# A change to a kernel

A Trainium2 kernel in raw Bass. Each change is traced through the code before it is run; then its result is given, and at the end why.

## The inputs

From the reference program:

~~~python
D_MODEL = 1024
BATCH = 1
SEQ = 128
DEPTH = 4
DEC_BATCH = 1
DEC_SEQ = 512
PAST_LEN = 128
GRID_W = 64
N_MIXERS = 3
N_ATTN_LAYERS = (DEPTH + 2) // 3
N_RWKV_LAYERS = (DEPTH + 1) // 3
N_POOL_LAYERS = DEPTH // 3
MLA_HEADS = 16
Q_LORA_RANK = 384
KV_LORA_RANK = 256
QK_NOPE_DIM = 64
QK_ROPE_DIM = 32
V_HEAD_DIM = 64
ROPE_THETA = 10000.0
Q_BLOCK = 128
RWKV_HEAD = 64
RWKV_HEADS = D_MODEL // RWKV_HEAD
DECAY_LORA = 64
AAA_LORA = 64
GATE_LORA = 128
RWKV_GN_EPS = 64e-5
POOL_WINDOWS = (2, 4, 8, 16)
POOL_GROUP = D_MODEL // len(POOL_WINDOWS)
D_FF = -(-8 * D_MODEL // (3 * 256)) * 256
ALPHA = (2 * DEPTH) ** 0.25
BETA = (8 * DEPTH) ** -0.25
LN_EPS = 1e-5
RMS_EPS = 1e-6
kernel_name = 'hybrid_mla_rwkv7_pool_diffusion_step'
~~~

The reference program's inputs, by name, type and shape:

~~~text
x_prompt: float32 [1, 128, 1024]
x_sample: float32 [1, 512, 1024]
cache_ckv: float32 [1, 2, 128, 256]
cache_kpe: float32 [1, 2, 128, 32]
state_wkv: float32 [1, 1, 2, 16, 64, 64]
c: float32 [1, 1024]
c_ctx: float32 [1024]
ada_w: float32 [4, 1024, 6144]
ada_b: float32 [4, 6144]
ln_g: float32 [4, 2, 1024]
ln_b: float32 [4, 2, 1024]
ffn_wg: float32 [4, 1024, 2816]
ffn_wu: float32 [4, 1024, 2816]
ffn_wd: float32 [4, 2816, 1024]
mla_wq_a: float32 [2, 1024, 384]
mla_q_norm: float32 [2, 384]
mla_wq_b: float32 [2, 384, 1536]
mla_wkv_a: float32 [2, 1024, 288]
mla_kv_norm: float32 [2, 256]
mla_wkv_b: float32 [2, 256, 2048]
mla_wo: float32 [2, 1024, 1024]
rwkv_mu: float32 [1, 6, 1024]
rwkv_wr: float32 [1, 1024, 1024]
rwkv_wk: float32 [1, 1024, 1024]
rwkv_wv: float32 [1, 1024, 1024]
rwkv_w0: float32 [1, 2, 1024]
rwkv_w1: float32 [1, 2, 1024, 64]
rwkv_w2: float32 [1, 2, 64, 1024]
rwkv_a0: float32 [1, 2, 1024]
rwkv_a1: float32 [1, 2, 1024, 64]
rwkv_a2: float32 [1, 2, 64, 1024]
rwkv_g1: float32 [1, 1024, 128]
rwkv_g2: float32 [1, 128, 1024]
rwkv_k_k: float32 [1, 1024]
rwkv_k_a: float32 [1, 1024]
rwkv_r_k: float32 [1, 16, 64]
rwkv_lnx_g: float32 [1, 1024]
rwkv_lnx_b: float32 [1, 1024]
rwkv_wo: float32 [1, 1024, 1024]
pool_w: float32 [1, 4, 256, 256]
pool_scale: float32 [1, 1024]
~~~

## The kernel

This version passes the check below. Parts that the changes do not touch are left out, as marked.

~~~python
from collections import namedtuple
from contextlib import ExitStack
import numpy as np
import concourse.bass as bass
from concourse import mybir
F32 = mybir.dt.float32
F32R = mybir.dt.float32r
U32 = mybir.dt.uint32
ALU = mybir.AluOpType
ACT = mybir.ActivationFunctionType
AX = mybir.AxisListType
P = 128
D = 1024
KD = D // P
TS, TP = 512, 128
T = TS + TP
HT = T // 2
DEPTH = 4
PAST = 128
GRID_W = 64
HEADS = 16
QR, KVR = 384, 256
NOPE, ROPE, VD = 64, 32, 64
FF = 2816
NF = FF // P
# ... lines 26 to 34 left out
CH = 8
RAW, RS = 3, 4
MIXER = [i % 3 for i in range(DEPTH)]
# ... lines 38 to 54 stand in the diff
CK = 64
NC = T // CK
# ... lines 57 to 67 left out
C_MLA_IN, C_MLA_V, C_MLA_HEADS, C_OUT = 6, 2, HEADS // 2, KD
C_RWKV_LORA, C_RWKV_UP, C_RWKV_RKV = 3, 5, 24
C_POOL = 2
HEADS_AT = C_MLA_IN + C_MLA_V
HEADS_AHEAD = 2
# ... lines 73 to 75 left out
LAYER_BASE = [0]
for _l in range(DEPTH):
    LAYER_BASE.append(LAYER_BASE[-1] + C_MIX[MIXER[_l]] + C_FFN)
NCHUNK = LAYER_BASE[-1]
# ... lines 80 to 100 left out
def unit_source(L, h):
    owed = OWED if L == 0 else 0
# ... lines 103 to 120 left out
MLA_IN = (3, 4, 5, 0, 1, 2)
# ... lines 122 to 167 left out
        self.tile, self.loop, self.owed = 0, None, False
# ... lines 169 to 187 left out
def build(nc, a, o):
    ctx = ExitStack()
    with ctx:
# ... lines 191 to 199 left out
        mods = [sb(f"mod{i}", [P, 48, 2]) for i in range(2)]
# ... lines 201 to 203 left out
        sc_c = sb("silu_c", [P, KD, 2])
# ... lines 205 to 208 left out
        ps = ctx.enter_context(nc.psum_tensor("ps", [P, 8, 512], F32))
# ... lines 210 to 212 left out
        pick = sb("pick", [P, 32])
        lnp = C("lnp").rearrange("p (l s g k) -> p l s g k", l=DEPTH, s=2, g=2)
        adab = C("adab").rearrange("p (l n) -> p l n", l=DEPTH)
# ... lines 216 to 222 left out
        w_land = [sem(f"w_land{i}") for i in range(RAW)]
        w_split = sem("w_split")
        w_hi_done = sem("w_hi_done")
        w_used = sem("w_used")
        w_part = [sem(f"w_part{i}") for i in range(RAW)]
        chain_dve, chain_act, chain_pool = sem("chain_dve"), sem("chain_act"), sem("chain_pool")
        stage_end = sem("stage_end")
        s_init, s_const, s_x = sem("s_init"), sem("s_const"), sem("s_x")
        ada_land = [sem(f"ada_land{i}") for i in range(ADA_SLOTS)]
        unit_land = [sem(f"unit_land{i}") for i in range(2)]
        unit_used, unit_red, unit_sum = sem("unit_used"), sem("unit_red"), sem("unit_sum")
# ... lines 234 to 237 left out
        def scope(fill):
            m = M()
            with ExitStack() as st:
                fill(m, lambda n, s, dt=F32: sb(n, s, dt, st))
            return m
        def f_ada(m, g):
# ... lines 244 to 254 stand in the diff
                m.acc = g(f"f_acc{L}", [P, 2, 512])
            return f
        def f_ln(t):
            def f(m, g):
                g(f"ln_gap{t}", [P, (KD if t % 2 else 2 * KD) * T])
                m.X, m.S = g(f"ln_X{t}", [P, 3, T]), g(f"ln_S{t}", [P, 5, T])
                m.diag = [m.X[:, n, :] for n in range(2)]
            return f
        def f_mla(L):
            def f(m, g):
# ... lines 265 to 282 left out
                m.diag = g(f"m_diag{L}", [P, BLOCKS, P])
                m.neg = g(f"m_neg{L}", [P, 2])
# ... lines 285 to 290 stand in the diff
            m.hset = [(g(f"r_hhi{i}", [P, KD, T], F32R), g(f"r_hlo{i}", [P, KD, T], F32R)) for i in range(2)]
            m.t32 = g("r_t32", [P, 2, T])
# ... lines 293 to 295 left out
        def f_rwb(m, g):
# ... lines 297 to 300 left out
            flat = lambda t: t.rearrange("p a t -> p (a t)").rearrange("p (c a t) -> p c a t", c=NC, a=2)
# ... lines 302 to 348 left out
        def f_pool(m, g):
            m.hhi, m.hlo = g("p_hhi", [P, KD, T], F32R), g("p_hlo", [P, KD, T], F32R)
            m.t32 = g("p_t32", [P, 2, T])
# ... lines 352 to 354 left out
            m.b = g("p_b", [P, 2, T + 64])
            m.cnt = g("p_cnt", [P, 4, T])
# ... lines 357 to 363 stand in the diff
        m_rwa, m_rwc, m_pool = scope(f_rwa), scope(f_rwc), scope(f_pool)
        r_d = nc.dram_tensor("r_scratch", (KD, P, T), F32, kind="Internal").ap()
# ... lines 366 to 386 left out
        q_mla = dict(zip(m_mla, uses("mla", dict(
# ... lines 388 to 404 left out
        def _(sp):
# ... lines 406 to 411 left out
            def stream(first, last):
                n = first
                while n < last:
                    loops = (last - n) // RAW
                    if n >= RAW and n % RAW == 0 and loops > 1:
                        with sp.Fori(0, loops) as i:
                            for u in range(RAW):
                                chunk(u, n, a["w"][i * RAW + (n + u)], i * RAW + (n + u - RAW + 1))
                        n += loops * RAW
                    else:
                        chunk(n % RAW, n, a["w"][n], n - RAW + 1 if n >= RAW else None)
                        n += 1
            def pieces(first, order, n0=0, n1=None):
                for n, runs in enumerate(order[n0:n1], first + n0):
                    if n >= RAW:
                        sp.wait_ge(w_split, n - RAW + 1)
                    k = 0
                    for c, k0, count in runs:
                        sp.dma_start(raw[:, n % RAW, k * P:(k + count) * P], a["w"][first + c][:, k0 * P:(k0 + count) * P]
                                     ).then_inc(w_part[n % RAW] if k else w_land[n % RAW], 16)
                        k += count
            def heads(L):
# ... lines 434 to 450 left out
                def values(j):
# ... lines 452 to 457 left out
                    for h in range(2):
                        n0 = j * P + 64 * h
                        sp.dma_start(m.v[b][HALF[h], :, :], v_d.rearrange("c (f t) n -> t (c f) n", f=2)[:, :, n0:n0 + CK]).then_inc(q.ldv, 16)
# ... lines 461 to 485 left out
                def inverses_in(j):
# ... lines 487 to 489 left out
                    if j >= 1:
                        sp.wait_ge(q.emptied, FILL["X", j - 1])
# ... lines 492 to 508 left out
                sp.dma_start(m.low[0:4 * UNITS, :, :],
                             a["pmask"][0:B, 1, 0:B].unsqueeze(0).to_broadcast([4 * UNITS, B, B])).then_inc(q.const, 16)
                pieces(first, order, len(order) - 1)
                for i in spans():
# ... lines 513 to 537 left out
                    if i == -2:
                        receptances(1)
                        stream(first + len(order), first + len(order) + RAW)
                    if 0 <= i + 1 < PAIRS:
# ... lines 542 to 562 stand in the diff
                else:
                    stream(LAYER_BASE[L], LAYER_BASE[L + 1])
        @block.gpsimd
        def _(pool):
            def split(raw_slot, slot, land, used, n1):
# ... lines 568 to 571 left out
                pool.wait_ge(w_hi_done, n1)
# ... lines 573 to 577 left out
            def stream(first, last):
                for n in range(first, last):
                    split(n % RAW, n % RS, 16 * (n // RAW + 1), n - RS + 1 if n >= RS else None, n + 1)
            def heads():
# ... lines 582 to 623 left out
                def centre(j):
                    pool.wait_ge(q.tmu, j + 1)
                    tt(m.ys[:, :, :], m.ys[:, :, :], m.mu[:, :].unsqueeze(2).to_broadcast(CC), ALU.subtract).then_inc(q.cen, 1)
# ... lines 627 to 654 left out
                tt(v[:, :, :], v[:, :, :], m.bon[FINAL % 4][:, :].unsqueeze(2).to_broadcast(CC), ALU.mult).then_inc(q.vb, 1)
            def attention(L):
                m, q = m_mla[L], q_mla[L]
                chunk = LAYER_BASE[L] + HEADS_AT + HEADS_AHEAD
# ... lines 659 to 662 left out
                def diagonal(j, u):
                    pool.wait_ge(q.rec, q.at.rec + 5 * j + u // 2 + 1)
                    if j:
# ... lines 666 to 671 stand in the diff
                    for u in range(BLOCKS):
                        diagonal(j, u)
                lo_part(HEADS // 2 - 1)
            mixed = MIXER.index(1)
            heads_at = LAYER_BASE[mixed] + C_RWKV_LORA + C_RWKV_UP + C_RWKV_RKV
            stream(0, HEADS_AT + HEADS_AHEAD)
            attention(0)
            stream(HEADS_AT + HEADS_AHEAD + HEADS // 2, LAYER_BASE[mixed])
            landed, order = [0] * RAW, rwkv_chunks()
            def rwkv_pieces(n0, n1):
                for n, runs in enumerate(order[n0:n1], LAYER_BASE[mixed] + n0):
                    if len(runs) > 1:
                        landed[n % RAW] += 16 * (len(runs) - 1)
                        pool.wait_ge(w_part[n % RAW], landed[n % RAW])
# ... lines 686 to 698 left out
        def _(pe):
# ... lines 700 to 702 left out
            def panel(KT, hi, lo, b, ready=None, between=None):
                for kt in range(KT):
# ... lines 705 to 710 left out
                    for w, r in ((wh, hi(kt)), (wl, hi(kt)), (wh, lo(kt))):
                        for h in range(2):
                            last = mm(ps[:, 2 * b + h, 0:HT], w, r[:, h * HT:(h + 1) * HT],
# ... lines 714 to 717 left out
            def ada():
                m = m_ada
                def turned_rows(cb):
# ... lines 721 to 727 stand in the diff
                        unit = 2 * cb + kh
                        pe.wait_ge(ada_lo, unit + 1)
                        hi, lo = m.hi[unit % ADA_SPLITS], m.lo[unit % ADA_SPLITS]
                        for n, r in enumerate((hi, lo)):
                            for k in range(4):
                                last = mm(ps[0:4, 4 + cb % 2, :], sc_hl[:, 4 * kh + k, :], r[:, k, :],
                                          start=kh == 0 and n == 0 and k == 0, stop=kh == 1 and n == 1 and k == 3)
# ... lines 735 to 742 stand in the diff
                chunks = [W.next(CH) for _ in pairs]
                ends = []
                both, last_pass = [(p, n) for p in range(len(pairs)) for n in range(2)], [(p, 2) for p in range(len(pairs))]
                for kt in range(KT):
# ... lines 747 to 750 left out
                    for p, n in both + last_pass if kt == 0 else [(p, n) for p in range(len(pairs)) for n in range(3)]:
# ... lines 752 to 755 left out
                        for h in range(2):
                            last = mm(ps[:, 2 * b + h, 0:HT], w, r[:, h * HT:(h + 1) * HT],
                                      start=kt == 0 and n == 0, stop=kt == KT - 1 and n == 2)
                            W.first(last)
                            if p and kt == KD - 1 and n == 0 and h == 0:
                                last.then_inc(w_used, 1)
# ... lines 762 to 771 stand in the diff
                selected(m_ffn[L].part, ADA_UNITS // 2).then_inc(unit_sum, 1)
            def shift_sums(t, upd, at):
                q = q_ln[t]
                pe.wait_ge(upd, at + 1)
                for h in range(2):
                    last = mm(ps[:, 6 + h, 0:HT], ones, x[:, 0, h * HT:(h + 1) * HT], start=True, stop=True)
# ... lines 778 to 783 left out
            def totals(t, upd, at):
                m, q = m_ln[t], q_ln[t]
                pe.wait_ge(q.sh, q.at.sh + KD - 2)
                pe.wait_ge(q.acc, q.at.acc + 1)
                turned(t, m.S[:, 0, :], 2)
                pe.wait_ge(q.acc, q.at.acc + 2)
                turned(t, m.S[:, 1, :], 3)
                pe.wait_ge(upd, at + KD)
# ... lines 792 to 799 left out
            def spread(t):
                m, q = m_ln[t], q_ln[t]
                for n in range(2):
                    pe.wait_ge(q.diag, q.at.diag + n + 1)
                    for h in range(2):
                        last = mm(ps[:, 6 - 2 * n + h, 0:HT], ones, m.diag[n][:, h * HT:(h + 1) * HT], start=True, stop=True)
                    last.then_inc(q.bc, 1)
                if t < 2 * DEPTH - 1:
                    run_on(0)
            def ffn(L):
                m, q = m_ffn[L], q_ffn[L]
                f0, dn = 0, 0
                for nf in FHALF:
                    for u in range(nf):
                        f = f0 + u
                        if f0 and u < 2:
                            pe.wait_ge(q.upd, q.at.upd + (dn if u else dn - 2))
                        if f >= 2:
                            pe.wait_ge(q.act, q.at.act + f - 1)
                        hi, lo = lambda k: m.hhi[:, k, :], lambda k: m.hlo[:, k, :]
# ... lines 820 to 824 left out
                    f0 += nf
                    pe.wait_ge(q.act, q.at.act + f0 - 1)
                    pairs = 4 if f0 < NF else 3
# ... lines 828 to 833 stand in the diff
                            unit_sums(L)
                        panel(nf, lambda k: m.ahi[:, k, :], lambda k: m.alo[:, k, :], c % pairs,
                              None if c else (q.lo, q.at.lo + f0 - nf)).then_inc(q.down, 1)
                        dn += 1
                        if f0 == NF and c == 1:
                            shift_sums(2 * L + 1, q.upd, q.at.upd + KD)
                totals(2 * L + 1, q.upd, q.at.upd + KD)
# ... lines 841 to 843 left out
            def out_proj(L, hhi, hlo, ready=None, between=None):
                q = q_out[L]
# ... lines 846 to 851 stand in the diff
                totals(2 * L, q.upd, q.at.upd)
                spread(2 * L)
            def mla(L):
                m, q = m_mla[L], q_mla[L]
                if L:
                    for last in twins(KD, lambda k: m.hhi[:, k, :], lambda k: m.hlo[:, k, :], (0, 1), splits(q_split[2 * L]), (q_split[2 * L].hi, q_split[2 * L].at.hi)):
                        last.then_inc(q.in_mm, 1)
                for p in range(2 if L else 0, 4):
                    panel(KD, lambda k: m.hhi[:, k, :], lambda k: m.hlo[:, k, :], p,
                          None if p else splits(q_split[2 * L])).then_inc(q.in_mm, 1)
                def squares_of(sq, KT, b):
# ... lines 863 to 865 left out
                    last.then_inc(q.sums, 1)
# ... lines 867 to 872 left out
                for p in range(4, 6):
                    b = 2 * p - 7
                    pe.wait_ge(q.in_ev, q.at.in_ev + p - 2)
                    panel(KD, lambda k: m.hhi[:, k, :], lambda k: m.hlo[:, k, :], b).then_inc(q.in_mm, 1)
# ... lines 877 to 974 left out
                for j in range(HEADS // 2):
# ... lines 976 to 987 left out
                        scores(j + 1, 0)
                        queries(j + 1, 1)
# ... lines 990 to 995 stand in the diff
                out_proj(L, m.hhi, m.hlo, None, outputs)
            def rwkv(L):
# ... lines 998 to 1122 left out
                def solve(j, s):
                    g = 10 * j + s
                    if s == 0:
                        pe.wait_ge(q.emptied, FILL["X", j])
# ... lines 1127 to 1178 left out
                def corner(j, name):
                    X, A = m.XF[j % 2], m.stage[j % 2]
# ... lines 1181 to 1329 left out
            def pooling(L):
                m, q, (lo, at) = m_pool, q_out[L], splits(q_split[2 * L])
                for c in range(KD):
                    if c >= 3:
                        pe.wait_ge(q.upd, q.at.upd + c - 2)
# ... lines 1335 to 1344 left out
            for L in range(DEPTH):
# ... lines 1346 to 1350 left out
        def _(act):
            end = Ends(act)
            ch = Chain(act, chain_act)
# ... lines 1354 to 1361 stand in the diff
                        nc.scalar.copy(m.hi[u % ADA_SPLITS][:, :, :], m.ring[u % ADA_SLOTS][:, :, :]).then_inc(ada_hi, 1)
                    if u >= 4 and u % 2 == 0:
                        cb = u // 2 - 2
                        act.wait_ge(ada_mm, 2 * cb + 2)
                        nc.scalar.copy(m.rows[0:4, cb * 512:(cb + 1) * 512], ps[0:4, 4 + cb % 2, :]).then_inc(ada_row, 1)
                act.wait_ge(s_x, 16)
                end()
                end()
            def load_unit(L, h):
                if h >= 2:
                    act.wait_ge(unit_used, USED_BASE[L] + h - 1)
# ... lines 1373 to 1376 left out
            def split_h(t, src, col, t32, hhi, ready=None):
                q = q_split[t]
                for kt in range(KD + 1):
                    if kt >= 1:
                        act.wait_ge(q.val, q.at.val + kt)
                        nc.scalar.copy(hhi[:, kt - 1, :], t32[:, (kt - 1) % 2, :]).then_inc(q.hi, 1)
# ... lines 1383 to 1391 left out
            def squares(t, upd, at):
                m, q = m_ln[t], q_ln[t]
                af(warm, eps[:, 3:4], ACT.Sqrt, bias=eps[:, 3:4])
                for c in range(KD):
                    if c < 2:
                        act.wait_ge(q.d, q.at.d + c + 1)
                    else:
                        act.wait_ge(upd, at + c + 1)
                    if c in (4, 5):
                        nc.scalar.copy(m.X[:, c - 3, :], x[:, c, :]).then_inc(q.cp, 1)
# ... lines 1402 to 1408 left out
            def ffn(L):
# ... lines 1410 to 1420 left out
                f0 = 0
# ... lines 1422 to 1437 left out
            def mla(L):
# ... lines 1439 to 1450 left out
                for kt in range(2):
                    act.wait_ge(q.in_mm, q.at.in_mm + kt + 1)
# ... lines 1453 to 1456 left out
                act.wait_ge(q.in_mm, q.at.in_mm + 4)
                nc.scalar.copy(halves(m.q32[:, 0, :]), pair(3)).then_inc(q.in_ev, 1)
                act.wait_ge(q.sums, q.at.sums + 1)
# ... lines 1460 to 1465 left out
                act.wait_ge(q.cd, q.at.cd + 2)
# ... lines 1467 to 1470 left out
                for kt in range(1, 3):
                    act.wait_ge(q.in_mm, q.at.in_mm + kt + 4)
# ... lines 1473 to 1481 left out
                act.wait_ge(q.sums, q.at.sums + 2)
# ... lines 1483 to 1485 left out
                act.wait_ge(q.cd, q.at.cd + 3)
# ... lines 1487 to 1508 left out
                def hi_part(j, n):
                    t0, t1 = ((0, TS), (TS, T))[n]
                    act.wait_ge(q.oev, q.at.oev + 2 * j + n + 1)
# ... lines 1512 to 1517 stand in the diff
                    if j:
                        hi_part(j - 1, 1)
# ... lines 1520 to 1526 left out
            def rwkv(L):
                m, q = m_rwa, q_rwa
                l = q_ln[2 * L - 1]
                def hi_tile(idx, kt):
                    act.wait_ge(q.val, KD * idx + kt + 1)
                    nc.scalar.copy(m.hset[HSET[idx]][0][:, kt, :], m.t32[:, kt % 2, :]).then_inc(q.hi, 1)
# ... lines 1533 to 1851 left out
            def pooling(L):
# ... lines 1853 to 1865 left out
                def hi_part(kt):
                    act.wait_ge(qq.val, qq.at.val + kt + 1)
                    nc.scalar.copy(m.hhi[:, kt, :], m.t32[:, kt % 2, :]).then_inc(qq.hi, 1)
# ... lines 1869 to 1879 left out
            nc.scalar.copy(sc_hi[:, :, :], sc_c[:, :, :]).then_inc(s_init, 1)
# ... lines 1881 to 1891 left out
        def _(dve):
            end = Ends(dve)
            ch = Chain(dve, chain_dve)
# ... lines 1895 to 1914 stand in the diff
                    last = tt(hmod[:, n, :, :], mod[:, 4 * KD:5 * KD, :], both(L, 0, n), ALU.mult)
                if L:
                    ts(lna[:, 1, :, :], lnp[:, L - 1, 1, :, :], ALPHA, None, ALU.mult)
                    for n in range(2):
                        last = tt(hmix[:, n, :, :], mod[:, KD:2 * KD, :], both(L - 1, 1, n), ALU.mult)
                ch(last)
                last = tt(hmod[:, 1, :, :], hmod[:, 1, :, :], mod[:, 3 * KD:4 * KD, :], ALU.add)
                if L:
                    last = tt(hmix[:, 1, :, :], hmix[:, 1, :, :], mod[:, 0:KD, :], ALU.add)
                ch(last)
# ... lines 1925 to 1930 stand in the diff
                    for cd in range(2):
                        by = sc_c[:, 4 * kh + k, cd:cd + 1]
                        if kh == 0 and k == 0:
                            last = ts(acc[:, cd, :], unit[:, k, :], by, None, ALU.mult)
                        else:
                            last = stt(acc[:, cd, :], unit[:, k, :], by, acc[:, cd, :], ALU.mult, ALU.add)
                    if k < 3:
                        ch(last)
                last.then_inc(unit_used, 1)
# ... lines 1940 to 1946 stand in the diff
                q = q_split[t]
                for kt in range(KD):
                    dve.wait_ge(q.hi, q.at.hi + kt + 1)
                    tt(hlo[:, kt, :], t32[:, kt % 2, :], hhi[:, kt, :].bitcast(F32), ALU.subtract).then_inc(q.lo, 1)
            def scale_x():
                for kt in range(KD):
                    last = ts(x[:, kt, :], x[:, kt, :], ALPHA, None, ALU.mult)
                ch(last)
            def gated(c, b, gate, done):
                for h, t0, t1, cd in PIECES:
# ... lines 1957 to 1966 left out
            def sums(t, c, upd, at):
                m, q = m_ln[t], q_ln[t]
                add = lambda out, src: nc.vector.tensor_reduce(out, src.rearrange("p c t -> p t c"), AX.X, ALU.add)
                if c == 1:
                    dve.wait_ge(q.ksum, q.at.ksum + 1)
                    dve.wait_ge(upd, at + 2)
                    for k in range(2):
                        shift(t, k).then_inc(q.d, 1)
                elif c == 3:
                    dve.wait_ge(q.d, q.at.d + 2)
                    dve.wait_ge(upd, at + 4)
                    add(m.X[:, 0, :], x[:, 0:4, :]).then_inc(q.red, 1)
# ... lines 1979 to 1981 left out
                elif c == 5:
                    dve.wait_ge(q.red, q.at.red + 2)
                    dve.wait_ge(q.cp, q.at.cp + 2)
                    add(m.S[:, 0, :], m.X[:, :, :]).then_inc(q.red, 1)
                    dve.wait_ge(q.sq, q.at.sq + 6)
                    add(m.S[:, 1, :], m.S[:, 2:5, :]).then_inc(q.red, 1)
                elif c == 6:
                    dve.wait_ge(q.red, q.at.red + 4)
                    dve.wait_ge(upd, at + 7)
                    tt(m.S[:, 0, :], m.S[:, 0, :], x[:, 6, :], ALU.add).then_inc(q.acc, 1)
                    dve.wait_ge(q.sq, q.at.sq + 7)
                    tt(m.S[:, 1, :], m.S[:, 1, :], m.S[:, 2, :], ALU.add).then_inc(q.acc, 1)
            def scales(t):
# ... lines 1995 to 1999 left out
                def diagonal(n, c):
                    tt(m.diag[n].rearrange("p (j t) -> p j t", j=NCH), ident.unsqueeze(1).to_broadcast([P, NCH, P]),
                       cols[:, c, :].unsqueeze(2).to_broadcast([P, NCH, P]), ALU.mult).then_inc(q.diag, 1)
# ... lines 2003 to 2032 left out
            def norm_and_split(t, t32, hhi, hlo, affine=True):
                qs = q_split[t + 1]
                def lo(kt):
                    dve.wait_ge(qs.hi, qs.at.hi + kt + 1)
                    tt(hlo[:, kt, :], t32[:, kt % 2, :], hhi[:, kt, :].bitcast(F32), ALU.subtract).then_inc(qs.lo, 1)
# ... lines 2038 to 2048 left out
            def ffn(L):
                m, q = m_ffn[L], q_ffn[L]
                norm_and_split(2 * L, m.t32, m.hhi, m.hlo, False)
                gate = mods[L % 2][:, 5 * KD:6 * KD, :]
                ahead = L + 1 < DEPTH
                f0, dn = 0, 0
                for nf in FHALF:
                    for u in range(nf):
                        f, b = f0 + u, u % 2
                        dve.wait_ge(q.sil, q.at.sil + f + 1)
                        tt(halves(m.a32[:, f % 2, :]), halves(m.sil[:, f % 2, :]), pair(2 * b + 1), ALU.mult).then_inc(q.act, 1)
                        dve.wait_ge(q.hi, q.at.hi + f + 1)
                        tt(m.alo[:, u, :], m.a32[:, f % 2, :], m.ahi[:, u, :].bitcast(F32), ALU.subtract).then_inc(q.lo, 1)
                        for h in UNITS_UP[L].get(f, ()) if ahead else ():
                            unit_step(L, h)
                    f0 += nf
# ... lines 2065 to 2076 stand in the diff
                        gated(c, c % (4 if f0 < NF else 3), gate, q.upd)
                        if f0 == NF:
                            sums(2 * L + 1, c, q.upd, q.at.upd + KD)
                        dn += 1
                        if ahead and c in (UNITS_DOWN, UNITS_END)[f0 == NF][L]:
                            unit_step(L, (UNITS_DOWN, UNITS_END)[f0 == NF][L][c])
                        if ahead and f0 == NF and c == 5:
                            modulation(L + 1)
                    dve.wait_ge(q.upd, q.at.upd + dn)
            def out_proj(L, gate):
# ... lines 2087 to 2095 left out
                dve.wait_ge(q.upd, q.at.upd + KD)
            def mla(L):
# ... lines 2098 to 2106 left out
                dve.wait_ge(q.in_mm, q.at.in_mm + 3)
# ... lines 2108 to 2110 left out
                for kt in range(2):
                    c = m.c32[:, kt, PAST:KEYS]
                    stt(c, c, kvn[:, kt:kt + 1], m.rs[:, 1, :], ALU.mult, ALU.mult).then_inc(q.cd, 1)
# ... lines 2114 to 2121 left out
                last.then_inc(q.cd, 1)
# ... lines 2123 to 2138 left out
                def maximum(j, u):
                    g, b = BLOCKS * j + u, 2 * (u % 2)
                    dve.wait_ge(q.sc, q.at.sc + g + 1)
                    s, over = (ps[:, b:b + 2, 0:HT], AX.XY) if u < 8 else (ps[:, b, 0:P], AX.X)
                    ch(nc.vector.tensor_reduce(m.mx[:, u % 2:u % 2 + 1], s, over, ALU.max))
                    ts(m.neg[:, u % 2:u % 2 + 1], m.mx[:, u % 2:u % 2 + 1], -SM_SCALE, None, ALU.mult).then_inc(q.nmax, 1)
                def turned(j, u):
                    g = 5 * j + u // 2
                    dve.wait_ge(q.tr, q.at.tr + BLOCKS * j + u + 1)
                    if g >= 2:
# ... lines 2149 to 2154 stand in the diff
                for j in range(HEADS // 2):
                    expanded(j)
# ... lines 2157 to 2164 left out
                    for u in range(8):
                        turned(j, u)
# ... lines 2167 to 2176 stand in the diff
                def neighbours(kt):
                    dve.wait_ge(q.st, kt + 1)
                    h, xx = x[:, kt, :], m.xx[:, kt, :]
                    cp(xx[:, 0:T:T - 1], h[:, 1:T - 1:T - 3])
                    cp(xx[:, TS - 1:TS + 1], h[:, TS - 2:TS + 2:3])
# ... lines 2182 to 2186 left out
                def lo_part(n):
# ... lines 2188 to 2190 left out
                    tt(lo[:, kt, :], m.t32[:, kt % 2, :], hi[:, kt, :].bitcast(F32), ALU.subtract).then_inc(q.lo, 1)
# ... lines 2192 to 2221 left out
                flat = lambda t: t.rearrange("p c t -> p (c t)")
                dve.wait_ge(q_rwa.mm, DOWNS)
                ts(m.cols[:, :], rwp[:, :, 5], -1.0, 1.0, ALU.mult, ALU.add).then_inc(q.ready, 1)
# ... lines 2225 to 2243 left out
                def scan(j):
# ... lines 2245 to 2247 left out
                    for d in range(2):
                        nc.vector.tensor_tensor_scan(flat(m.PS[:, d, :, :]), flat(m.keep[:, :, :]), flat(m.LW[:, d, :, :]), 0.0, ALU.mult, ALU.add).then_inc(q.scan, 1)
                def norms(j):
# ... lines 2251 to 2253 left out
                    cp(m.nkk[:, :].rearrange("p (a n) -> p a n", n=64), m.nrm[:, :].unsqueeze(2).to_broadcast([P, 2 * NCH, 64])).then_inc(q.spr, 1)
# ... lines 2255 to 2268 left out
                def mean(j):
                    dve.wait_ge(q.tsum, j + 1)
                    ch(nc.vector.tensor_reduce(m.mu[:, :], m.ys[:, :, :], AX.X, ALU.add))
                    ts(m.mu[:, :], m.mu[:, :], 1.0 / 64, None, ALU.mult).then_inc(q.tmu, 1)
                def variance(j):
                    dve.wait_ge(q.tsq, j + 1)
                    nc.vector.tensor_reduce(m.var[:, :], m.y2[:, :, :], AX.X, ALU.add).then_inc(q.tvar, 1)
# ... lines 2276 to 2278 left out
                def gated_output(j, n):
# ... lines 2280 to 2286 left out
                    tt(z[:, t], ps[:, bank, 0:HT], m.gate[:, t], ALU.mult).then_inc(q.emptied, 1)
# ... lines 2288 to 2290 left out
                def final_norm(j):
# ... lines 2292 to 2301 left out
                    nc.vector.tensor_reduce(m.var[:, :], y2, AX.X, ALU.add).then_inc(q.tvar, 1)
# ... lines 2303 to 2323 left out
                def inverse_end(j):
                    cp(m.T[N], m.Z)
                    cp(m.L[j % 2][N], m.Z.rearrange("p i c -> p c i")).then_inc(q.inv, 1)
# ... lines 2327 to 2434 left out
            def pooling(L):
# ... lines 2436 to 2438 left out
                def lo_part(kt):
                    dve.wait_ge(qq.hi, qq.at.hi + kt + 1)
                    tt(m.hlo[:, kt, :], m.t32[:, kt % 2, :], m.hhi[:, kt, :].bitcast(F32), ALU.subtract).then_inc(qq.lo, 1)
                def body(kt):
# ... lines 2443 to 2453 left out
                    t32 = m.t32[:, kt % 2, :]
# ... lines 2455 to 2556 left out
def weight_tiles(w):
# ... lines 2558 to 2564 left out
    for L in range(DEPTH):
# ... lines 2566 to 2610 left out
        f0 = 0
# ... lines 2612 to 2622 left out
def kernel(**inputs):
# ... lines 2624 to 2629 left out
    stream = np.empty((NCHUNK, P, CH, P), np.float32)
# ... lines 2631 to 2672 left out
~~~

## The check

Each version is built for the chip and then run in the instruction-level simulator with its race detector on. The run must end, and the outputs must be finite and agree with the reference within bounds. A version can fail by a data race, a semaphore race, a deadlock, NaN or inf, wrong values, a read of memory that it has not written, or a refusal by the build. The simulator fills memory that was never written with NaN and refuses most reads of bytes that still belong to an earlier tile.

## Change 1, to the kernel above

~~~diff
--- before.py
+++ after.py
@@ -38,17 +38,22 @@
 ADA_SLOTS, ADA_SPLITS = 4, 3
 ADA_UNITS = 24
 UNIT = 4 * 512
-OWED = 0
-LATE_STEPS = ADA_LATE = 0
-UNITS_OF = [ADA_UNITS] * (DEPTH - 1)
+ADA_FIRST = 8
+ADA_LATE = 6
+LATE_STEPS = KD * ADA_LATE
+LATE_BUFFERS = 3
+LATE_PAIR = 7
+OWED = 4
+UNITS_OF = [ADA_UNITS + OWED] + [ADA_UNITS] * (DEPTH - 2)
 UNIT_BASE = [sum(UNITS_OF[:_l]) for _l in range(DEPTH - 1)]
 USED_BASE = [LATE_STEPS + _n for _n in UNIT_BASE]
 RED_BASE = [ADA_LATE + _n // 2 for _n in UNIT_BASE]
 _UP = {**{_f: (_f,) for _f in range(10)}, **{_f: (_f + 2,) for _f in range(12, 20)}}
-UNITS_UP = [_UP] * (DEPTH - 1)
-UNITS_TURN = [(10, 11)] * (DEPTH - 1)
-UNITS_DOWN = [{1: 12, 4: 13}] * (DEPTH - 1)
-UNITS_END = [{0: 22, 1: 23}] * (DEPTH - 1)
+_UP0 = {**{_f: (_f,) for _f in range(4)}, 4: (4, 5), 5: (6,), 6: (7,), 7: (8, 9), 8: (10,), 9: (11,), **{_f: (_f + 6,) for _f in range(12, 20)}}
+UNITS_UP = [_UP0] + [_UP] * (DEPTH - 2)
+UNITS_TURN = [(12, 13)] + [(10, 11)] * (DEPTH - 2)
+UNITS_DOWN = [{2: 14, 3: 15, 5: 16, 6: 17}] + [{1: 12, 4: 13}] * (DEPTH - 2)
+UNITS_END = [{0: 26, 1: 27}] + [{0: 22, 1: 23}] * (DEPTH - 2)
 FFN_WORDS = (2 * KD + 2 * FHALF[0] + 6) * T
 RUN_ON = 6
 LEVELS = 6
@@ -244,11 +249,17 @@
             m.rows = g("ada_rows", [4, 6 * D])
             m.hi, m.lo = ([g(f"ada_{n}{i}", [P, 4, 512], F32R) for i in range(ADA_SPLITS)] for n in ("hi", "lo"))
             m.ring = [g(f"ada_ring{i}", [P, 4, 512]) for i in range(ADA_SLOTS)]
+        def f_late(m, g):
+            g("late_gap0", [P, 6 * T])
+            m.acc = [g("late_acc0", [P, 2, 512])]
+            g("late_gap1", [P, 2 * T - 1024 + 6 * T])
+            m.step = [g(f"late_step{i}", [P, 512]) for i in range(LATE_BUFFERS)]
+            m.acc.append(g("late_acc1", [P, 2, 512]))
         def f_ffn(L):
             def f(m, g):
                 m.hhi, m.hlo = g(f"f_hhi{L}", [P, KD, T], F32R), g(f"f_hlo{L}", [P, KD, T], F32R)
                 m.t32 = g(f"f_t32{L}", [P, 2, T])
-                m.part = m.t32[:, 0, 0:ADA_UNITS // 2 * 32]
+                m.part, m.owed = m.t32[:, 0, 0:ADA_UNITS // 2 * 32], m.t32[:, 1, 0:OWED // 2 * 32]
                 m.sil, m.a32 = g(f"f_sil{L}", [P, 2, T]), g(f"f_a32{L}", [P, 2, T])
                 m.ahi, m.alo = g(f"f_ahi{L}", [P, FHALF[0], T], F32R), g(f"f_alo{L}", [P, FHALF[0], T], F32R)
                 m.unit = [g(f"f_unit{L}{i}", [P, 4, 512]) for i in range(2)]
@@ -285,6 +296,7 @@
                 m.total = g(f"m_total{L}", [P, BLOCKS])
                 m.rc = g(f"m_rc{L}", [P, BLOCKS])
                 m.mx = g(f"m_mx{L}", [P, 2])
+                m.part = g(f"m_part{L}", [P, 32 * ADA_LATE]) if L == 0 else None
             return f
         def f_rwa(m, g):
             m.hid = {k: (g(f"r_{k}hi", [P, T], F32R), g(f"r_{k}lo", [P, T], F32R)) for k in "wag"}
@@ -357,7 +369,7 @@
         m_rwb = scope(f_rwb)
         whi = sb("w_hi", [P, RS, CH * P], F32R)
         wlo = sb("w_lo", [P, RS, CH * P], F32R)
-        m_ada = scope(f_ada)
+        m_ada, m_late = scope(f_ada), scope(f_late)
         m_ffn = [scope(f_ffn(L)) for L in range(DEPTH)]
         m_ln = [scope(f_ln(t)) for t in range(2 * DEPTH)]
         m_mla = {L: scope(f_mla(L)) for L in range(DEPTH) if MIXER[L] == 0}
@@ -542,21 +554,41 @@
                         inverses_out(i + 1)
                         inverses_in(i + 1)
             src = a["ada_w"][0].rearrange("(k p) n -> p k n", p=P)
-            for u in range(ADA_UNITS):
+            for u in range(ADA_FIRST):
                 slot = u % ADA_SLOTS
-                if u == ADA_SLOTS:
-                    sp.dma_start(x[:, :, :], a["x"].rearrange("k p t -> p k t")).then_inc(s_x, 16)
                 if u >= ADA_SLOTS:
                     sp.wait_ge(ada_lo, u - ADA_SLOTS + 1)
                 sp.dma_start(m_ada.ring[slot][:, :, :],
                              src[:, 4 * (u % 2):4 * (u % 2) + 4, (u // 2) * 512:(u // 2 + 1) * 512]
                              ).then_inc(ada_land[slot], 16)
+            pieces(0, [[(c, 0, CH)] for c in MLA_IN], 0, 1)
+            sp.dma_start(x[:, :, :], a["x"].rearrange("k p t -> p k t")).then_inc(s_x, 16)
+            def late_step(s):
+                c, k = divmod(s, KD)
+                if s == 0:
+                    sp.wait_ge(q_mla[0].in_mm, q_mla[0].at.in_mm + C_MLA_IN)
+                if s >= LATE_BUFFERS:
+                    sp.wait_ge(unit_used, s - LATE_BUFFERS + 1)
+                cb = c + ADA_FIRST // 2
+                sp.dma_start(m_late.step[s % LATE_BUFFERS][:, :], a["ada_w"][0][k * P:(k + 1) * P, cb * 512:(cb + 1) * 512]
+                             ).then_inc(ada_land[s % LATE_BUFFERS], 16)
             for L in range(DEPTH):
                 if MIXER[L] == 1:
                     held = LAYER_BASE[L] + C_RWKV_LORA + C_RWKV_UP + C_RWKV_RKV + RAW
                     pieces(LAYER_BASE[L], rwkv_chunks(), 0, -2)
                     heads(L)
                     stream(held, LAYER_BASE[L + 1])
+                elif L == 0:
+                    pieces(0, [[(c, 0, CH)] for c in MLA_IN], 1)
+                    n = HEADS_AT + HEADS_AHEAD + RAW
+                    stream(C_MLA_IN, n)
+                    for s in range(LATE_BUFFERS):
+                        late_step(s)
+                    for j in range(LATE_PAIR):
+                        stream(n + j, n + j + 1)
+                        for s in range(LATE_PAIR * j + LATE_BUFFERS, min(LATE_PAIR * (j + 1) + LATE_BUFFERS, LATE_STEPS)):
+                            late_step(s)
+                    stream(n + LATE_PAIR, LAYER_BASE[1])
                 elif MIXER[L] == 0:
                     pieces(LAYER_BASE[L], [[(c, 0, CH)] for c in MLA_IN])
                     stream(LAYER_BASE[L] + C_MLA_IN, LAYER_BASE[L + 1])
@@ -666,6 +698,8 @@
                         pool.wait_ge(q.av, q.at.av + 5 * j - (1 if u < 8 else 0))
                     nc.gpsimd.tensor_tensor(m.diag[:, u, :], ident, m.rc[:, u:u + 1].to_broadcast([P, P]), ALU.mult).then_inc(q.diag, 1)
                 for j in range(HEADS // 2):
+                    if L == 0 and j == LATE_PAIR:
+                        pool.wait_ge(unit_used, LATE_STEPS)
                     if j:
                         lo_part(j - 1)
                     stream(chunk + j, chunk + j + 1)
@@ -721,7 +755,7 @@
                     pe.wait_ge(ada_row, cb + 1)
                     for n in range(4 * cb, 4 * cb + 4):
                         mm(ps[:, 6, 2 * n:2 * n + 2], m.rows[0:4, n * P:(n + 1) * P], fold, start=True, stop=True)
-                for cb in range(12):
+                for cb in range(ADA_FIRST // 2):
                     if cb >= 2:
                         pe.wait_ge(ada_row, cb - 1)
                     for kh in range(2):
@@ -735,8 +769,8 @@
                         last.then_inc(ada_mm, 1)
                     if cb >= 2:
                         turned_rows(cb - 2)
-                turned_rows(10)
-                turned_rows(11)
+                turned_rows(ADA_FIRST // 2 - 2)
+                turned_rows(ADA_FIRST // 2 - 1)
                 end()
                 end()
             def twins(KT, hi, lo, pairs, ready, highs):
@@ -762,10 +796,10 @@
                         if n == 2:
                             ends.append(last)
                 return ends[-len(pairs):]
-            def selected(sums, n):
+            def selected(sums, n, b=2):
                 part = sums.rearrange("p (c d t r) -> p c t d r", c=n, d=2, r=4)
                 for r in range(4):
-                    last = mm(ps[32 * r:32 * r + 32, 2, HT:HT + 8 * n], pick[:, :], part[:, :, :, :, r], start=True, stop=True)
+                    last = mm(ps[32 * r:32 * r + 32, b, HT:HT + 8 * n], pick[:, :], part[:, :, :, :, r], start=True, stop=True)
                 return last
             def unit_sums(L):
                 pe.wait_ge(unit_red, RED_BASE[L] + UNITS_OF[L] // 2)
@@ -828,6 +862,11 @@
                     for c in range(KD):
                         if c == 1:
                             pe.wait_ge(q.act, q.at.act + f0)
+                        if L == 0 and f0 < NF and c == 1:
+                            pe.wait_ge(unit_red, ADA_LATE + OWED // 2)
+                            selected(m.owed, OWED // 2, 6).then_inc(unit_sum, 1)
+                        if L == 0 and f0 < NF and c == 3:
+                            pe.wait_ge(q.upd, q.at.upd + 1)
                         if c >= pairs:
                             pe.wait_ge(q.upd, q.at.upd + dn - pairs + 1)
                         if f0 == NF and L + 1 < DEPTH and c == 4:
@@ -846,6 +885,8 @@
                 for c in range(KD):
                     if c >= 3:
                         pe.wait_ge(q.upd, q.at.upd + c - 2)
+                    if L == 0 and c == 2:
+                        pe.wait_ge(q.upd, q.at.upd + 1)
                     panel(KD, lambda k: hhi[:, k, :], lambda k: hlo[:, k, :], c % 3, None if c else ready, None if c else between).then_inc(q.mm, 1)
                     if c == 1:
                         shift_sums(2 * L, q.upd, q.at.upd)
@@ -990,6 +1031,9 @@
                     weighted(j, 4)
                     if ahead:
                         scores(j + 1, 1)
+                if L == 0:
+                    pe.wait_ge(unit_red, ADA_LATE)
+                    selected(m.part[:, :], ADA_LATE, 4).then_inc(unit_sum, 1)
                 def outputs(kt):
                     if kt in (0, HEADS // 2 - 1):
                         pe.wait_ge(q.olo, q.at.olo + 2 * (kt + 1 if kt else HEADS // 2 - 1))
@@ -1354,8 +1398,8 @@
             af = nc.scalar.activation
             def ada():
                 m = m_ada
-                for u in range(ADA_UNITS + 3):
-                    if u < ADA_UNITS:
+                for u in range(ADA_FIRST + 3):
+                    if u < ADA_FIRST:
                         act.wait_ge(ada_land[u % ADA_SLOTS], 16 * (u // ADA_SLOTS + 1))
                         if u >= ADA_SPLITS:
                             act.wait_ge(ada_mm, u - ADA_SPLITS + 1)
@@ -1512,6 +1556,8 @@
                     nc.scalar.copy(m.hhi[:, j, t0:t1], m.O[:, t0:t1]).then_inc(q.ohi, 1)
                 for j in range(HEADS // 2):
                     expanded(j)
+                    if L == 0 and j == 7:
+                        act.wait_ge(unit_red, ADA_LATE - 1)
                     if j:
                         hi_part(j - 1, 0)
                     exponential(j, 0)
@@ -1895,20 +1941,24 @@
             tt, ts, stt, cp = nc.vector.tensor_tensor, nc.vector.tensor_scalar, nc.vector.scalar_tensor_tensor, nc.vector.tensor_copy
             def ada():
                 m = m_ada
-                for u in range(ADA_UNITS):
+                for u in range(ADA_FIRST):
                     dve.wait_ge(ada_hi, u + 1)
                     tt(m.lo[u % ADA_SPLITS][:, :, :], m.ring[u % ADA_SLOTS][:, :, :], m.hi[u % ADA_SPLITS][:, :, :].bitcast(F32),
                        ALU.subtract).then_inc(ada_lo, 1)
                 end()
-                ch(cp(mods[0][:, :, :], ps[:, 6, 0:96].rearrange("p (n c) -> p n c", c=2)))
-                modulation(0)
+                ch(cp(mods[0][:, 0:16, :], ps[:, 6, 0:32].rearrange("p (n c) -> p n c", c=2)))
+                shifted(0, 0, 16)
                 end()
-            def modulation(L):
+            def shifted(L, n0, n1):
                 mod = mods[L % 2]
-                ch(tt(mod[:, :, :], mod[:, :, :], adab[:, L, :].unsqueeze(2).to_broadcast([P, 48, 2]), ALU.add))
+                ch(tt(mod[:, n0:n1, :], mod[:, n0:n1, :], adab[:, L, n0:n1].unsqueeze(2).to_broadcast([P, n1 - n0, 2]), ALU.add))
                 for part in (1, 4):
-                    s = mod[:, part * KD:(part + 1) * KD, :]
-                    ch(ts(s, s, 1.0, None, ALU.add))
+                    if n0 <= part * KD < n1:
+                        s = mod[:, part * KD:(part + 1) * KD, :]
+                        ch(ts(s, s, 1.0, None, ALU.add))
+            def modulation(L, n0=0, n1=6 * KD):
+                mod = mods[L % 2]
+                shifted(L, n0, n1)
                 both = lambda l, s, n: lnp[:, l, s, n, :].unsqueeze(2).to_broadcast([P, KD, 2])
                 ts(lna[:, 0, :, :], lnp[:, L, 0, :, :], ALPHA, None, ALU.mult)
                 for n in range(2):
@@ -1925,6 +1975,7 @@
             def unit_step(L, h):
                 m = m_ffn[L]
                 c, kh = divmod(h, 2)
+                owed = OWED if L == 0 else 0
                 dve.wait_ge(unit_land[h % 2], 16 * (UNIT_BASE[L] // 2 + h // 2 + 1))
                 acc, unit = m.acc, m.unit[h % 2]
                 for k in range(4):
@@ -1940,7 +1991,7 @@
                 dve.wait_ge(unit_used, USED_BASE[L] + h + 1)
                 if kh:
                     flat = acc.rearrange("p d n -> p (d n)")
-                    out = m.part[:, 32 * c:32 * c + 32]
+                    out = m.owed[:, 32 * c:32 * c + 32] if h < owed else m.part[:, 32 * c - 16 * owed:32 * c - 16 * owed + 32]
                     nc.vector.tensor_reduce(out, flat.rearrange("p (b x) -> p b x", x=32), AX.X, ALU.add, apply_transpose=True).then_inc(unit_red, 1)
                     dve.wait_ge(unit_red, RED_BASE[L] + c + 1)
             def split_lo(t, t32, hhi, hlo):
@@ -2065,12 +2116,16 @@
                     if ahead and f0 < NF:
                         for h in UNITS_TURN[L]:
                             unit_step(L, h)
+                    if L == 0 and f0 < NF:
+                        dve.wait_ge(unit_sum, 2)
+                        ch(cp(mods[0][:, 40:48, :], ps[:, 6, HT:HT + 16].rearrange("p (t c) -> p t c", c=2)))
+                        shifted(0, 40, 48)
                     for c in range(KD):
                         if f0 == NF and c >= 2:
                             pre_shift(2 * L + 1, c)
                         dve.wait_ge(q.down, q.at.down + dn + 1)
                         if ahead and f0 == NF and c == 4:
-                            dve.wait_ge(unit_sum, L + 1)
+                            dve.wait_ge(unit_sum, L + 3)
                             ch(cp(mods[(L + 1) % 2][:, :, :], ps[:, 2, HT:HT + 96].rearrange("p (t c) -> p t c", c=2)))
                         if f0 < NF:
                             dve.wait_ge(q.xa, q.at.xa + c + 1)
@@ -2149,6 +2204,23 @@
                         dve.wait_ge(q.av, q.at.av + g - 1)
                     b, n = (4, 512) if u < 8 else (5, P)
                     cp(m.pt[:, g % 2, u % 2, 0:n], ps[:, b, 0:n]).then_inc(q.ptd, 1)
+                def late_step(s):
+                    c, k = divmod(s, KD)
+                    dve.wait_ge(ada_land[s % LATE_BUFFERS], 16 * (ADA_FIRST // ADA_SLOTS + s // LATE_BUFFERS + 1))
+                    if k == 0 and c >= 2:
+                        dve.wait_ge(unit_red, c - 1)
+                    step, acc = m_late.step[s % LATE_BUFFERS], m_late.acc[c % 2]
+                    for cd in range(2):
+                        by = sc_c[:, k, cd:cd + 1]
+                        if k:
+                            last = nc.vector.scalar_tensor_tensor(acc[:, cd, :], step[:, :], by, acc[:, cd, :], ALU.mult, ALU.add)
+                        else:
+                            last = nc.vector.tensor_scalar(acc[:, cd, :], step[:, :], by, None, ALU.mult)
+                    last.then_inc(unit_used, 1)
+                    dve.wait_ge(unit_used, s + 1)
+                def late_total(c):
+                    flat = m_late.acc[c % 2].rearrange("p d n -> p (d n)").rearrange("p (b x) -> p b x", x=32)
+                    nc.vector.tensor_reduce(m.part[:, 32 * c:32 * c + 32], flat, AX.X, ALU.add, apply_transpose=True).then_inc(unit_red, 1)
                 def reciprocals(j, qt):
                     dve.wait_ge(q.pexp, q.at.pexp + BLOCKS * j + 2 * qt + 2)
                     nc.vector.reciprocal(m.rc[:, 2 * qt:2 * qt + 2], m.total[:, 2 * qt:2 * qt + 2]).then_inc(q.rec, 1)
@@ -2167,10 +2239,19 @@
                         maximum(j, u + 2)
                         if u % 2:
                             reciprocals(j, u // 2)
+                        s = LATE_PAIR * j + u
+                        if L == 0 and u < LATE_PAIR and s < LATE_STEPS:
+                            late_step(s)
+                            if s % KD == KD - 1:
+                                late_total(s // KD)
                     turned(j, 9)
                     reciprocals(j, 4)
                 output(HEADS // 2 - 1, 0)
                 output(HEADS // 2 - 1, 1)
+                if L == 0:
+                    dve.wait_ge(unit_sum, 1)
+                    ch(cp(mods[0][:, 16:40, :], ps[:, 4, HT:HT + 8 * ADA_LATE].rearrange("p (t c) -> p t c", c=2)))
+                    modulation(0, 16, 40)
                 out_proj(L, mods[L % 2][:, 2 * KD:3 * KD, :])
             def rwkv(L):
                 m, q = m_rwa, q_rwa
~~~

### Trace

Step 1. Hunks in order.
- Constants: ADA_FIRST=8, ADA_LATE=6, LATE_STEPS=48, 3 step buffers, LATE_PAIR=7, OWED=4; unit tables for layer 0 grow to 28.
- Buffers: `f_late` overlay (acc0, three steps, acc1); `m.owed` in `t32[:,1]`; `m_part0`.
- SP: ada loop of 8 units, chunk 0 prefetched, x moved, `late_step` interleaved with `stream`.
- Pool: wait `unit_used` 48 at pair 7.
- PE: ada over 4 column blocks; `selected` takes a bank; new uses in bank 4 (MLA end) and bank 6 (FFN), with two `q.upd` waits.
- Act: ada of 8; wait `unit_red` 5 at pair 7.
- DVE: `shifted`/`modulation` by ranges, late steps and totals, offsets in `unit_step`, `unit_sum` L+3.

Step 2. Do the short ada loops balance? Act runs u=0..10; row copies occur at u=4,6,8,10, cb=0..3, each after `ada_mm` 2cb+2, up to 8. PE produces 8 units. `turned_rows` runs 0,1 inside the loop, then 2,3. Columns n=0..15 fill `ps[:,6,0:32]`, and DVE copies exactly 0:32 after `end()`. `shifted(0,0,16)` takes part 1 (8) and skips part 4 (32<16 is false). Balanced.

Step 3. Which modulation columns are due, and are all written before use? Late c=0..5 read cb=c+4, blocks 4..9, mods 16..40. Owed units h=0..3 are c=0,1, so cb 10, 11, mods 40..48. The `owed` body of `unit_source` is left out, but its name agrees. The out-projection gate is 16:24 and `hmod` needs 24:40; both follow `modulation(0, 16, 40)`. The FFN gate 40:48 is read by DVE's `gated` after `shifted(0, 40, 48)`. Part 4 at 32 gets its +1 in the 16..40 call; the 40..48 call adds no 1 (40<=32 is false). Each `ch` closes DVE read-after-write. No column is read early in the printed lines.

Step 4. Chunk stream. `pieces(...,0,1)` issues n=0; the second call enumerates from first+1, n=1..5. Then n=13, `stream(6,13)`: at 6, loops=2, Fori covers 6..11, then 12 alone. Singles 13..19 follow, then `stream(20,...)`. Every chunk goes once, in Pool's order.

Step 5. Semaphore values. After eight ada units each `ada_land` slot stands at 32. Step 0 waits 16*(2+0+1)=48; step 47, slot 2, waits 16*(2+15+1)=288, and that slot receives sixteen late loads: 32+256=288. A reload of slot s%3 waits `unit_used` s-2, that is step s-3 done, so only one DMA per slot is in flight. `unit_used` reaches 48, the base of USED_BASE=[48,76,100]. `unit_red` reaches 6; RED_BASE=[6,20,32]; `unit_sums(0)` waits 6+14=20. `unit_sum`: 1 for late, 2 for owed, 3 for L=0, then 4, 5; waits 1, 2, L+3 agree.

Step 6. Can the interleaving deadlock? DVE pair j runs s=7j..7j+6 (pair 6: 42..47). SP iteration j issues 7j+3..7j+9 after chunk 13+j. Pair 0: steps 0..2 follow chunk 12, which needs `w_split` 10, Pool's first stream. Steps 3.. need chunk 13, hence `w_split` 11, Pool's chunk 10 at pair 0, which needs `w_used` 7, chunk 6, a value chunk.
Middle, j=3: step 24 needs chunk 16, thus Pool's chunk 13 in pair 3, after `lo_part(2)`. That needs Act's `hi_part(2, 1)`, placed just after `exponential(3, 0)`. The u loop of DVE is printed whole and holds no output, so the outputs of pair 2 must lie in the left-out lines before it. Pool's chunk needs `w_used` 10, chunk 9, a head of pair 1.
Last: step 47 needs `unit_used` 45, step 44, pair 6. Pool's wait for 48 stands at pair 7, after all diagonals of pair 6; step 47 is at u=5 of pair 6. Act's `unit_red` 5 is met at s=39, pair 5. No cycle appears.

Step 7. Overlay addresses in words, T=640: acc0 3840..4864; gap1 256+3840; steps 8960..10496; acc1 10496..11520. MLA allocations at the front are left out; with hhi, hlo, t32 first (as `f_pool` does) hhi is 0..5120, hlo 5120..10240, t32 10240..11520, so the overlay ends exactly at 18T. Acc0 lies in hhi tiles 6,7, steps in hlo tiles 6,7 and the head of t32.
Old readers: step 0 waits `in_mm` 6, all six input panels (4 plus 2), and DVE writes acc only after a step lands, so the order carries over.
New writers: `hi_part(6)` follows `unit_red` 5, when acc0's last total (c=4) is done; `lo_part(6)` follows step 47. Acc1's last total precedes `unit_red` 6, PE, `unit_sum` 1, and only then DVE's `q.upd`, which guards `m.X` at 16T. The overlay closes.

Step 8. Accumulator hazards. Each late step ends with a wait on its own `unit_used`, so k+1 reads finished sums, and `late_total` reads after step 8c+7. For c=2, `unit_red` 1 is awaited before acc0 is overwritten. At k=0 `tensor_scalar` starts fresh, so no unwritten bytes enter. All `scalar_tensor_tensor` inputs start at partition 0, so the quadrant rule for two SBUF inputs, which the Trainium skill gives under VectorE: DVE Perf Modes, is not touched.

Step 9. Bank 4. `selected(m.part,6,4)` views 192 as (6,2,4,4) and writes columns 320..368, four quadrants, each with start. DVE last reads bank 4 in `turned(7,7)`; PE's final weighted work consumes that pair, and its `ptd` wait is in left-out lines. The DVE copy waits `unit_sum` 1. PE next writes banks 0..3 for c=0,1; c=2 takes banks 4,5 after `q.upd` 1, which follows the copy. The Trainium skill, page PSUM — Partial Sum Buffer, makes any two engines on one bank and quadrant collide; this wait keeps them apart.

Step 10. Bank 6 in the FFN. At c=1, PE waits `q.act` at f0, so DVE's reads of pair 3 are over; then `unit_red` 8, given at f=3. Panels c=1,2 use banks 2..5; c=3 uses 6,7 after `q.upd`+1. DVE does the copy before its c loop, so that increment follows it. PE's c=1 does not wait for DVE's c=0, so `unit_sum` 2 comes.

Step 11. Unit tables. UNITS_UP gives 0..11 and 18..25, turn 12,13, down 14..17, end 26,27: all 28. Part columns: h=5 gives 64-64=0; h=27 gives 416-64=352, ending at 384. Owed fills 0..64 of `t32[:,1]`, first written at f=1, after `lo(7)` has waited for Act's last copy. Act's load schedule is left out. `m_part0` adds 768 bytes; no total can be formed.

Step 12. No fault follows from the printed lines. The riskiest access is the overlay over hhi/hlo tiles 6,7, closed by `pool.wait_ge(unit_used, LATE_STEPS)` and `act.wait_ge(unit_red, ADA_LATE - 1)`. What remains open is the left-out MLA layout and Act's load order. The forecast is a pass.

Verdict before the run: it passes the check (chance of passing: 82 in 100).

### Result

The version passed the check.

## Why change 1 passed

A near version failed with a data race:

~~~text
PsumBankConflict: PSUM bank conflict (core 0): PE WRITE(ps) and the earlier DVE READ(ps) both use PSUM bank 2, partitions 0-31, and nothing orders them: the earlier instruction is DVE instruction #467 and engine PE is only synchronized with DVE instructions through #466.
Prior Instruction I-35952 : DVE TensorCopy wait:S[unit_sum]>=1 out=[dt.float32@mod0_set+32:[[96, 128], [1, 48]]] in=[dt.float32@ps_set+1344:[[4096, 128], [1, 48]]]  update:S[chain_dve]++1
[cut]
~~~

From that version to this one (the hunks that bear on the fault; 3 others are left out):

~~~diff
--- before.py
+++ after.py
@@ -797,8 +797,8 @@
                             ends.append(last)
                 return ends[-len(pairs):]
-            def selected(sums, n):
+            def selected(sums, n, b=2):
                 part = sums.rearrange("p (c d t r) -> p c t d r", c=n, d=2, r=4)
                 for r in range(4):
-                    last = mm(ps[32 * r:32 * r + 32, 2, HT:HT + 8 * n], pick[:, :], part[:, :, :, :, r], start=True, stop=True)
+                    last = mm(ps[32 * r:32 * r + 32, b, HT:HT + 8 * n], pick[:, :], part[:, :, :, :, r], start=True, stop=True)
                 return last
             def unit_sums(L):
@@ -884,4 +886,6 @@
                     if c >= 3:
                         pe.wait_ge(q.upd, q.at.upd + c - 2)
+                    if L == 0 and c == 2:
+                        pe.wait_ge(q.upd, q.at.upd + 1)
                     panel(KD, lambda k: hhi[:, k, :], lambda k: hlo[:, k, :], c % 3, None if c else ready, None if c else between).then_inc(q.mm, 1)
                     if c == 1:
@@ -1030,5 +1034,5 @@
                 if L == 0:
                     pe.wait_ge(unit_red, ADA_LATE)
-                    selected(m.part[:, :], ADA_LATE).then_inc(unit_sum, 1)
+                    selected(m.part[:, :], ADA_LATE, 4).then_inc(unit_sum, 1)
                 def outputs(kt):
                     if kt in (0, HEADS // 2 - 1):
@@ -2247,5 +2251,5 @@
                 if L == 0:
                     dve.wait_ge(unit_sum, 1)
-                    ch(cp(mods[0][:, 16:40, :], ps[:, 2, HT:HT + 8 * ADA_LATE].rearrange("p (t c) -> p t c", c=2)))
+                    ch(cp(mods[0][:, 16:40, :], ps[:, 4, HT:HT + 8 * ADA_LATE].rearrange("p (t c) -> p t c", c=2)))
                     modulation(0, 16, 40)
                 out_proj(L, mods[L % 2][:, 2 * KD:3 * KD, :])
~~~

The place most easily broken is the hand-over of layer 0's late modulation sums. PE writes them with `selected(m.part[:, :], ADA_LATE, 4)`, and DVE copies `ps[:, 4, HT:HT + 8 * ADA_LATE]`. `out_proj` then gives panels c=0 and c=1 banks 0..3 with no `q.upd` wait, and c=2 takes banks 4 and 5. Before c=2, PE waits for `q.upd` at `q.at.upd + 1`, which DVE gives only after that copy in its own order. `shift_sums`, called after c=1, already waits for that same count, so the added `if L == 0 and c == 2` repeats it. The move to bank 4 is what matters.

The near version put these sums in bank 2. Its message names the DVE TensorCopy waiting on `unit_sum` >= 1, reading at offset 1344 = 2·512 + 320, 48 values per partition: this copy. The PE writer is cut from the message; likely it is panel c=1, which owns banks 2 and 3 and starts without waiting on DVE.

The deciding rule, from the PSUM page and the message: two engines may not touch one bank and quadrant unordered, even at other columns. In the FFN, the owed sums use bank 6, and c=3 waits for `q.upd` before reusing it.

The trace in hindsight. Step 9 decided it: columns 320..368 of bank 4, panels c=0 and c=1 in banks 0..3, and c=2 after `q.upd` 1. Step 10 closes the same question for bank 6.

Step 9 leaves out that `shift_sums` already waits for `at + 1`.

Step 6 (where pair 2's outputs lie), step 7 (the MLA layout), step 9 (the final `ptd` wait) and step 11 (Act's loads) rested on left-out lines. The pass settles in the simulator the doubts about overlay and load order; the chip was not run.

To carry over. When a small result is parked in spare columns of a PSUM bank, check which later matmul reuses that bank and whether its wait covers the engine still reading. A wait on the data's arrival does not cover it, unless the increment waited for is ordered after that read.
